# A change to a kernel

A Trainium2 kernel in raw Bass. Each change is traced through the code before it is run; then its result is given, and at the end why.

## The inputs

From the reference program:

~~~python
D_MODEL = 1024
BATCH = 1
SEQ = 512
DEPTH = 1
GDN_HEADS = 8
GDN_DK = 128
GDN_DV = 128
GDN_CONV = 4
CHUNK = 64
SC_WIDTH = D_MODEL
SC_CONV = 3
D_FF_RAW = (8 * D_MODEL + 2) // 3
D_FF = (D_FF_RAW + 255) // 256 * 256
EPS = 1e-6
N_MOD = 6
QK_W = GDN_HEADS * GDN_DK
V_W = GDN_HEADS * GDN_DV
QKV_W = 2 * QK_W + V_W
Q_OFF = 0
K_OFF = Q_OFF + QK_W
V_OFF = K_OFF + QK_W
Z_OFF = V_OFF + V_W
A_OFF = Z_OFF + V_W
BETA_OFF = A_OFF + GDN_HEADS
SCB_OFF = BETA_OFF + GDN_HEADS
SCC_OFF = SCB_OFF + SC_WIDTH
SCX_OFF = SCC_OFF + SC_WIDTH
GA_OFF = SCX_OFF + SC_WIDTH
GB_OFF = GA_OFF + D_MODEL
IN_COLS = GB_OFF + D_MODEL
DEPTH_2 = 2
N_MIXERS = 4
NORM_EPS = 1e-6
ROPE_THETA = 10000.0
HEAD_DIM = 64
NEG_INF = -1e30
POOL_WINDOWS = (2, 4, 8, 16)
POOL_GROUP = D_MODEL // len(POOL_WINDOWS)
DIFF_HEADS = D_MODEL // (2 * HEAD_DIM)
DIFF_SUBLN_EPS = 1e-5
Q_BLOCK = 128
LRU_WIDTH = D_MODEL
LRU_BLOCKS = D_MODEL // HEAD_DIM
LRU_BLOCK_DIM = LRU_WIDTH // LRU_BLOCKS
LRU_CONV = 4
def setup_inputs(seed=0):
    out = dict(first_inputs(seed))
    for name, value in second_inputs(seed + 1).items():
        if name != "x":
            out[name + "_2"] = value
    return out
def setup_inputs(seed=0):
    import zlib
    import numpy as np
    out = dict(_drawn_inputs(seed))
    spreads = {}
    factors = {'norm1_w': 6.455,
     'gdn_norm_w': 64.0,
     'norm2_w': 64.0,
     'diff_lam_q1_2': 4.619,
     'diff_lam_k1_2': 3.298,
     'diff_lam_k2_2': 2.911,
     'ffn_conv_b_2': 4.737,
     'gdn_a_log': 3.138}
    for name, (base, spread) in spreads.items():
        noise = np.random.default_rng([zlib.crc32(name.encode()), seed]).standard_normal(out[name].shape)
        drawn = base * np.exp(spread * noise) if base else spread * noise
        out[name] = jnp.asarray(drawn.astype(out[name].dtype))
    for name, factor in factors.items():
        out[name] = (out[name] * factor).astype(out[name].dtype)
    return out
~~~

## The kernel

This version passes the check below. Parts that the changes do not touch are left out, as marked.

~~~python
from contextlib import ExitStack
import numpy as np
import concourse.bass as bass
from concourse import mybir
F32, F32R, I32 = mybir.dt.float32, mybir.dt.float32r, mybir.dt.int32
ALU = mybir.AluOpType
ACT = mybir.ActivationFunctionType
AX_X = mybir.AxisListType.X
MULT, ADD, SUB = ALU.mult, ALU.add, ALU.subtract
P = 128
T = 512
D = 1024
KD = D // P
NC = T // P
H = 8
FF = 2816
KF = FF // P
UPS = KF // 2
RING = 4
WINDOWS = (2, 4, 8, 16)
# ... lines 21 to 23 left out
EPS = 1e-6
# ... lines 25 to 32 left out
V_BADA, V_BADAF, V_N1, V_N2, V_NF, V_C, V_MIX, V_PSC, V_FIN = 0, 48, 64, 72, 80, 88, 96, 112, 120
V_CONV, V_SCONV, V_GNW, V_SUB = 128, 224, 248, 249
V_FCW = (256, 384)
# ... lines 36 to 42 left out
S_HALF, S_GNW, S_PI2, S_SUB, S_LAM = 0, 1, 2, 3, 4
S_DT = 5
S_MS, S_RSTD, S_KSQ, S_KSS, S_KN = 8, 12, 16, 20, 24
S_EG, S_ELAST, S_ELEFT, S_LEFT, S_OMS, S_ON = 28, 32, 36, 40, 44, 48
S_KB, S_KBEG, S_KDEC, S_G = 52, 56, 60, 64
S_POOL, S_SHSQ, S_SQX = 68, 72, 73
S_OSQ, S_QSQ, S_ADA = 80, 84, 88
S_MAX, S_NEG, S_SUM, S_REC, S_L = 16, 20, 24, 28, 32
W_GAIN, W_CROSS, W_SHIFT, W_SQ = 3, 4, 5, 6
def constants():
# ... lines 53 to 70 left out
    for n in range(NC):
        for g, w in enumerate(WINDOWS):
            first, last = np.maximum(t - w // 2, 0), np.minimum(t + w // 2, T)
            share = (s + P * n >= first) & (s + P * n < last)
            full = share / (last - first).astype(np.float32) - (s + P * n == t)
            lo, hi = band_span(n, g)
            bands[:, n, g, 0:hi - lo] = full[:, lo:hi]
    return tile, masks, bands
def band_span(n, g):
    half = WINDOWS[g] // 2
# ... lines 81 to 84 left out
        self.slot, self.raw = n0 % RING, n0 % 2
        self.before = n0 + step * i
        self.loads = n0 // 2 + (step // 2) * i
    def ahead(self):
        return Tile(self.n0 + RING, self.step, self.i)
class Stage:
    def __init__(self, tile0, tiles, base, banks, times):
        self.tile0, self.tiles, self.base, self.banks, self.times = tile0, tiles, base, banks, times
    def tile(self, t, i):
        return Tile(self.tile0 + t, self.tiles, i) if self.times > 1 else Tile(self.tile0 + t)
    def out(self, j, i):
        b = self.banks[j]
        loop = self.banks.count(b) * i if self.times > 1 else 0
        return b, self.base[b] + self.banks[:j].count(b) + loop
    def after_first(self):
        base = [n + self.banks.count(b) for b, n in enumerate(self.base)]
# ... lines 101 to 104 left out
    def stage(self, tiles, banks, times=1):
        s = Stage(self.tiles, tiles, tuple(self.outs), tuple(banks), times)
        self.tiles += tiles * times
        for b in range(8):
            self.outs[b] += s.banks.count(b) * times
        return s
# ... lines 111 to 130 left out
HEAD_FILL.update(y0=2, v_new0=2, o_turn=4)
# ... lines 132 to 157 left out
def block_kernel(nc, a, out):
    x_kept = nc.dram_tensor("x_kept", (P, KD, T), F32, kind="Internal").ap()
    stream = Stream()
# ... lines 161 to 163 left out
    LAST = stream.stage(12, [0, 1] * 6)
    GATE = stream.stage(8, [0, 1] * 4, 2)
    WO = stream.stage(4, [5, 6, 0, 1], 2)
    UP = [stream.stage(4, [0, 1, 5, 6], UPS)]
    DOWN = [stream.stage(12, [0, 1] * 2, 2)]
    POOLW = stream.stage(2, [5, 6, 0, 1] * 2)
    UP.append(stream.stage(4, [5, 6, 0, 1], UPS))
    DOWN.append(stream.stage(12, [0, 1] * 2, 2))
    ATT_Q = stream.stage(3, [5, 6, 1])
    ATT_0 = stream.stage(3, [0, 1, 0])
    ATT_H = [stream.stage(3, [0, 1, 0] if _h % 2 else [1, 0, 1]) for _h in range(H - 2)]
# ... lines 175 to 185 stand in the diff
    def split_base(r):
# ... lines 187 to 192 stand in the diff
    ctx = ExitStack()
    with ctx:
        place = [(nc.sbuf_base + 511) // 512 * 512]
        def sb(name, shape, dt=F32, at=None):
            size = int(np.prod(shape[1:])) * 4
            off = place[0] if at is None else at
            if at is None:
                place[0] += size
            assert off + size <= nc.sbuf_usable_end, (name, off + size, nc.sbuf_usable_end)
            return nc.alloc_sbuf_tensor_at(name, list(shape), dt, offset=off)
        raw = sb("raw", [P, 2, KD, P])
        w_hi = sb("w_hi", [P, RING, KD, P], F32R)
        w_lo = sb("w_lo", [P, RING, KD, P], F32R)
        x = sb("x", [P, KD, T])
        h_hi_at = place[0]
# ... lines 208 to 214 left out
        vec = sb("vec", [P, 4 * P])
# ... lines 216 to 219 left out
        small = sb("small", [P, 96])
# ... lines 221 to 228 left out
        tmp = sb("tmp", [P, 6, T])
        wide = place[0]
        end = nc.sbuf_usable_end // 512 * 512
        ident, ones = cst[:, C_ID:C_ID + P], cst[:, C_ONE:C_ONE + P]
# ... lines 233 to 257 left out
        act_hi = sb("act_hi", [P, KF, T], F32R, at=wide)
        act_lo = sb("act_lo", [P, KF, T], F32R, at=wide + 2048 * KF)
# ... lines 260 to 264 left out
        at = {n: sb("at_" + n, [P, T], at=wide + 2048 * j) for j, n in enumerate(names)}
        at.update({n: sb("at_" + n, [P, T], at=wide + 4096 * KF + 2048 * j) for j, n in enumerate(("cos", "sin"))})
# ... lines 267 to 269 left out
        at.update({n: sb("at_" + n, [P, T], F32R, at=wide + 2048 * (6 + j)) for j, n in enumerate(split_names)})
        prob = sb("prob", [P, 2, 2, T], at=wide + 2048 * 12)
        a_sb = sb("a_sb", [P, 2, T], at=wide + 2048 * 16)
        at_hi = sb("a_t_hi", [P, NC, T], F32R, at=wide + 2048 * 18)
        at_lo = sb("a_t_lo", [P, NC, T], F32R, at=wide + 2048 * 22)
        ao_hi = sb("ao_hi", [P, H, T], F32R, at=wide + 2048 * 26)
# ... lines 276 to 281 stand in the diff
        y_half, u_half = [ps[0:64, b, 0:2 * P].rearrange("p (n c) -> p n c", n=NC) for b in (4, 6)]
        x_half = ps[0:64, 5, 0:P].rearrange("p (n c) -> p n c", n=NC)
        def part_z(v, p):
            return v[:, T * p:T * p + T]
        def chunks(v):
            return v.rearrange("p (n c) -> p n c", n=NC)
        def part(v, n):
            return v[:, P * n:P * n + P]
        def halves(v, which):
            return v.rearrange("p (n a two c) -> p n a two c", n=NC, a=2, two=2)[:, :, :, which]
        ones_pairs = ones[:, 0:64].rearrange("p (a c) -> p a c", a=2).unsqueeze(1).to_broadcast([P, NC, 2, 32])
# ... lines 293 to 302 left out
        def col4(c):
            return small[:, c:c + NC]
# ... lines 305 to 308 left out
        def col(buf, c):
            return buf[:, c:c + 1] if isinstance(c, int) else buf[:, bass.ds(c, 1)]
# ... lines 311 to 314 left out
        def sem(name):
            return ctx.enter_context(nc.semaphore(name))
        w_landed = [sem("w_landed0"), sem("w_landed1")]
        hi_ready, lo_ready = sem("hi_ready"), sem("lo_ready")
        tile_done = sem("tile_done")
        out_used = {b: sem(f"out_used{b}") for b in (0, 1, 5, 6, 7)}
        cst_in, pack_in, x_in, ab_in = sem("cst_in"), sem("pack_in"), sem("x_in"), sem("ab_in")
        ada_in = [sem(f"ada_in{k}") for k in range(KD)]
        masks_in, x_sq, ada_row, pro_row = sem("masks_in"), sem("x_sq"), sem("ada_row"), sem("pro_row")
        bands_in, pos_in, lam_in_s, out_done = sem("bands_in"), sem("pos_in"), sem("lam_in_s"), sem("out_done")
        pro_pe, pro_act, pro_dve, pro_pool = sem("pro_pe"), sem("pro_act"), sem("pro_dve"), sem("pro_pool")
        x_even, x_odd = sem("x_even"), sem("x_odd")
        ada0_own, ab_act, ab_dve, ab_pe = sem("ada0_own"), sem("ab_act"), sem("ab_dve"), sem("ab_pe")
        mod_ready = sem("mod_ready")
        sq_own, sq_done = sem("sq_own"), sem("sq_done")
        fsq_act, fsq_add = sem("fsq_act"), sem("fsq_add")
        n_pe, n_dve, n_pool, sq_last = sem("n_pe"), sem("n_dve"), sem("n_pool"), sem("sq_last")
        n_t, n_ht, n_hi, h_ready = sem("n_t"), sem("n_ht"), sem("n_hi"), sem("h_ready")
        g_pe, g_dve, g_act, g_pool = sem("g_pe"), sem("g_dve"), sem("g_act"), sem("g_pool")
        cv_act, cv_dve, sc_dve = sem("cv_act"), sem("cv_dve"), sem("sc_dve")
        ada_land = [sem("ada_land0"), sem("ada_land1")]
        ada_own, ada_all = sem("ada_own"), sem("ada_all")
        sc_split, mixed, mix_hi, mix_lo = sem("sc_split"), sem("mixed"), sem("mix_hi"), sem("mix_lo")
        f_act, f_dve, f_hi, f_lo = sem("f_act"), sem("f_dve"), sem("f_hi"), sem("f_lo")
        pl_hi, pl_lo, pl_sq, pl_own = sem("pl_hi"), sem("pl_lo"), sem("pl_sq"), sem("pl_own")
        pl_cross, pl_scaled, pl_sums, pl_mean = sem("pl_cross"), sem("pl_scaled"), sem("pl_sums"), sem("pl_mean")
        pl_rstd, pl_shift, shift_out, pl_z = sem("pl_rstd"), sem("pl_shift"), sem("shift_out"), sem("pl_z")
# ... lines 342 to 349 stand in the diff
        def by_tile(v):
            return v.rearrange("(r p) -> r p", p=P)
        def by_row_tile(v):
            return v.rearrange("j (r p) -> (j r) p", p=P)
        vectors = ((V_C, by_tile(a["c"][0])), (V_BADA, by_tile(a["b_ada"][0])), (V_BADAF, by_tile(a["b_ada_f"])),
                   (V_N1, by_tile(a["norm1_w"][0])), (V_N2, by_tile(a["norm2_w"][0])), (V_NF, by_tile(a["normf_w"])),
                   (V_MIX, by_row_tile(a["mix_norm_2"])), (V_PSC, by_tile(a["pool_scale_2"][0])),
                   (V_FIN, by_tile(a["final_norm_2"])), (V_CONV, by_row_tile(a["gdn_conv_w"][0])),
# ... lines 358 to 366 left out
        w_dn = [rows(w) for w in (a["w_ffn_out"][0], a["ffn_w_down_2"][0], a["ffn_w_down_2"][1])]
# ... lines 368 to 378 left out
        def _(sp):
# ... lines 380 to 451 left out
            with sp.Fori(0, 2) as i:
# ... lines 453 to 455 left out
            with sp.Fori(0, 2) as i:
                for m in range(4):
                    load(WO.tile(m, i), cols(w_o, i * (4 * P) + m * P))
            def feed_forward(f):
                with sp.Fori(0, UPS) as i:
# ... lines 461 to 466 stand in the diff
                            k = min(KD, KF - KD * c)
                            load(DOWN[f].tile(3 * m + c, i), cols(w_dn[f], i * (4 * P) + m * P, KD * c, k), k)
            feed_forward(0)
            for t in range(2):
                tile = POOLW.tile(t, 0)
                sp.wait_ge(lo_ready, tile.before - 1)
                dst = raw[:, tile.raw].rearrange("p (g k e) c -> p (g k) (e c)", g=2, k=2)
                sp.dma_start(dst, pool_w[:, 2 * t:2 * t + 2].rearrange("p g k c -> p (g k) c"))\
                  .then_inc(w_landed[tile.raw], 16)
            sp.wait_ge(tile_done, DOWN[0].tile(9, 1).before + 1)
            sp.dma_start(bands[:], a["const_bands"]).then_inc(bands_in, 16)
            sp.dma_start(pos_i[0:1, :], a["positions_2"].rearrange("(o t) -> o t", o=1)).then_inc(pos_in, 16)
            for n, name in enumerate(("diff_lam_q1_2", "diff_lam_k1_2", "diff_lam_q2_2", "diff_lam_k2_2")):
                sp.dma_start(lam_in[:, n // 2, n % 2], a[name]).then_inc(lam_in_s, 16)
            feed_forward(1)
            for t, which in enumerate((1, 0, 2)):
                load(ATT_Q.tile(t, 0), cols(w_qkv, which * D))
            for h, stage in enumerate([ATT_0] + ATT_H):
                for t, which in enumerate((1, 0, 2)):
                    load(stage.tile(t, 0), cols(w_qkv, (h + 1) * P + which * D))
            for m in range(KD):
                load(ATT_7.tile(m, 0), cols(rows(w_ao), m * P, 0, H - 1), H - 1)
            tile = ATT_WO.tile(0, 0)
            sp.wait_ge(lo_ready, tile.before - 1)
# ... lines 491 to 496 stand in the diff
                    sp.wait_ge(ready, n + 1)
                    sp.dma_start(out_t[:, n, cs], o_tok[:, n, cs]).then_inc(out_done, 16)
            sp.wait_ge(out_done, 16 * KD)
        @block.gpsimd
        def _(pool):
            minus_half = small[:, S_HALF:S_HALF + 1].to_broadcast([P, NC])
# ... lines 503 to 513 left out
            def factor(r):
                pool.wait_ge(n_dve, r + 1)
                nc.gpsimd.tensor_tensor(col4(S_RSTD), col4(S_MS), minus_half, ALU.pow).then_inc(n_pool, 1)
            def sum_seven(stage):
                for m in range(KD - 1):
                    b, before = stage.out(m % 4, m // 4)
                    pool.wait_ge(out_used[b], before + 1)
                    add_square(m)
            pool.wait_ge(pro_dve, 2)
            nc.gpsimd.memset(small[:, S_HALF:S_HALF + 1], -0.5).then_inc(pro_pool, 1)
# ... lines 524 to 532 left out
            def head(h, splits=None):
# ... lines 534 to 564 left out
                nc.gpsimd.tensor_tensor(col4(S_ON), col4(S_OMS), minus_half, ALU.pow).then_inc(g_pool, 1)
# ... lines 566 to 573 left out
            for half in range(2):
                ms = slice(4 * half, 4 * half + 4)
                pool.wait_ge(mixed, 4 * half + 4)
                nc.gpsimd.dma_start(x[:, ms], x_kept[:, ms]).then_inc(x_back[half], 16)
            pool.wait_ge(mix_lo, KD)
            sum_seven(WO)
            factor(N_FFN)
            sum_seven(DOWN[0])
            factor(N_OUT1)
            pool.wait_ge(pl_mean, 1)
            nc.gpsimd.tensor_tensor(col4(S_POOL), col4(S_MS), minus_half, ALU.pow).then_inc(pl_rstd, 1)
            factor(N_FFN0)
            sum_seven(DOWN[1])
            factor(N_ATT)
            def att_head(h):
                pool.wait_ge(t_dve, step(ATT_DVE, "mean", h))
                nc.gpsimd.tensor_tensor(col4(S_ON), col4(S_OMS), minus_half, ALU.pow).then_inc(t_pool, 1)
# ... lines 591 to 598 stand in the diff
                if isinstance(tile.before, int) and tile.before >= N_TILES:
                    return
                act.wait_ge(w_landed[tile.raw], 16 * tile.loads + 16)
                if tile.n0 >= RING:
                    act.wait_ge(tile_done, tile.before - 3)
                nc.scalar.activation(w_hi[:, tile.slot], raw[:, tile.raw], ACT.Copy).then_inc(hi_ready, 1)
            def next_tile(stage, t, i):
                tile = stage.tile(t, i)
                split(tile.ahead())
                act.wait_ge(tile_done, tile.before + 1)
                return stage.out(t, i)
            def weighted(m):
                b, before = DOWN[0].out(m % 4, m // 4)
                act.wait_ge(out_used[b], before + 1)
                nc.scalar.activation(h_hi[:, m], x[:, m], ACT.Copy, scale=col(wsc[:, W_GAIN], m)).then_inc(pl_hi, 1)
                if m >= 3:
                    act.wait_ge(pl_scaled, m - 2)
                nc.scalar.activation(tmp[:, 2 + m % 2] if m else scaled_sq, x[:, m], ACT.Square,
                                     scale=col(wsc[:, 2], m)).then_inc(pl_sq, 1)
            def shifted(m):
                act.wait_ge(n_t, m + 1)
                nc.scalar.activation(x[:, m], tmp[:, 2 + m % 2], ACT.Identity, bias=col(mod, SHF + m)).then_inc(n_ht, 1)
            def shifted_hi(r, shift):
                for m in range(KD):
                    act.wait_ge(n_ht, scaled_base(r) + m + 1)
                    nc.scalar.activation(h_hi[:, m], tmp[:, 2 + m % 4], ACT.Identity, bias=shift(m)).then_inc(n_hi, 1)
            def unnormed_hi(r, gain, m):
                nc.scalar.activation(h_hi[:, m], x[:, m], ACT.Copy, scale=col(vec, gain + m)).then_inc(n_hi, 1)
            def keep_rows(r):
                act.wait_ge(n_pe, 2 * r + 2)
                nc.scalar.activation(sq_tmp[:], bank(3), ACT.Copy).then_inc(rows_out, 1)
            def square(r, m):
                if m >= 6:
                    act.wait_ge(fsq_add, (KD - 2) * DVE_SUMS.index(r) + 1)
                nc.scalar.activation(tmp[:, m % 6], x[:, m], ACT.Square).then_inc(fsq_act, 1)
            def square_last(stage):
# ... lines 635 to 656 stand in the diff
            act.wait_ge(pro_dve, 2)
            act.dma_start(small[0:H, S_DT:S_DT + 1], a["gdn_dt_bias"][0].rearrange("(p o) -> p o", o=1)).then_inc(ab_in, 16)
            act.dma_start(alog[:], a["gdn_a_log"].to_broadcast([P, H])).then_inc(ab_in, 16)
            act.wait_ge(pro_dve, 3)
            nc.scalar.activation(cact[:, 0], vec[:, V_C:V_C + KD], ACT.Tanh, scale=0.5).then_inc(pro_act, 1)
            split(Tile(0))
            split(Tile(1))
            for m in range(1, KD, 2):
                act.wait_ge(pro_pe, m + 2)
                nc.scalar.activation(x[:, m], bank(m), ACT.Copy).then_inc(x_odd, 1)
            for n in range(NC):
                squares = nc.scalar.activation(o_tok[:, n], x_tok[:, n], ACT.Square,
                                               accum_out=small[:, S_SQX + n:S_SQX + n + 1])
            squares.then_inc(x_sq, 1)
            act.wait_ge(pro_row, 1)
            nc.scalar.activation(ada0_sum[0:1, 0:T], bank(4)[0:1], ACT.Copy).then_inc(ada_row, 1)
# ... lines 673 to 676 left out
            def decay_exp():
# ... lines 678 to 680 left out
                nc.scalar.activation(ab[1][:], ab[1][:], ACT.Exp, scale=-1.0).then_inc(ab_act, 1)
                act.wait_ge(ab_in, 32)
                nc.scalar.activation(alog[:], alog[:], ACT.Exp).then_inc(ab_act, 1)
            def conv_tap(stage, t, i, n, hh):
                b, before = stage.out(t, i)
                act.wait_ge(tile_done, stage.tile(t, i).before + 1)
# ... lines 687 to 720 left out
            def head(stage, i, h, late=None):
                more = stage is HEAD
                def ahead(t):
                    split(stage.tile(t, i).ahead())
# ... lines 725 to 732 left out
                for n in range(NC):
                    k_sq = nc.scalar.activation(part(gd["y_t"], n), part(bank(2), n), ACT.Square,
                                                accum_out=small[:, S_KSQ + n:S_KSQ + n + 1])
# ... lines 736 to 751 left out
                for n in range(NC):
                    q_sq = nc.scalar.activation(part(gd["th"], n), part(bank(5), n), ACT.Square, scale=(P * EPS) ** 0.5,
                                                accum_out=small[:, S_QSQ + n:S_QSQ + n + 1])
# ... lines 755 to 792 left out
                for n in range(NC):
                    after_pe(f"o{n}")
                    nc.scalar.activation(part(gd["dia"], n), part(bank(O_BANK[n]), n), ACT.Square,
                                         accum_out=small[:, S_OSQ + n:S_OSQ + n + 1]).then_inc(g_act, 1)
# ... lines 797 to 832 left out
            def rope_tables():
                act.wait_ge(rp_dve, 8)
                nc.scalar.activation(at["sin"][:], tmp[:, 0], ACT.Sin).then_inc(rp_act, 1)
                nc.scalar.activation(tmp[:, 1], tmp[:, 0], ACT.Abs).then_inc(rp_act, 1)
# ... lines 837 to 839 left out
            def feed_forward(f):
                base = 0 if f == 0 else 2 * UPS + 4 * UPS * (f - 1)
                own = 4 * UPS * (f - 1)
                with act.Fori(0, UPS) as i:
                    for j in range(2):
                        if f == 0:
                            b, before = next_tile(UP[f], 2 * j, i)
                            nc.scalar.activation(tmp[:, j], bank(b), ACT.Tanh, scale=0.5).then_inc(f_act, 1)
                        else:
# ... lines 849 to 851 left out
                            nc.scalar.activation(tmp[:, 2 + j], tmp[:, j], ACT.Identity,
                                                 bias=col(vec, 2 * i + (V_FCB + KF * (f - 1) + j)),
                                                 scale=col(vec, 2 * i + (V_FCW[f - 1] + KF + j))).then_inc(f_act, 1)
                            act.wait_ge(f_dve, 4 * i + (own + 2 * j + 2))
                            nc.scalar.activation(tmp[:, j], tmp[:, 2 + j], ACT.Gelu).then_inc(f_act, 1)
                        split(UP[f].tile(2 * j + 1, i).ahead())
                        b, before = UP[f].out(2 * j + 1, i)
                        if f == 0:
                            act.wait_ge(out_used[b], before + 1)
                        else:
                            act.wait_ge(f_gu, 2 * i + (2 * UPS * (f - 1) + j + 1))
# ... lines 863 to 868 stand in the diff
                        square_last(DOWN[f])
                        if f == 1:
                            unnormed_hi(N_ATT, V_MIX + KD, m)
                    split(DOWN[f].tile(n % 12, n // 12).ahead())
                    if f == 0 and n % 3 == 2:
                        weighted(m)
                    if f == 1 and n % 3 == 2 and m < KD - 1:
# ... lines 876 to 885 stand in the diff
            for p in range(2):
                act.wait_ge(pl_shift, p + 1)
                nc.scalar.activation(part_z(shift_z, p), bank(p), ACT.Copy).then_inc(shift_out, 1)
            for m in range(4):
# ... lines 890 to 892 left out
            for n in (2, 3):
                nc.scalar.activation(bands[:, n], bands[:, n], ACT.Copy, scale=small[:, S_POOL + n:S_POOL + n + 1])\
# ... lines 895 to 909 left out
            def rope_swap(stage, t, n):
                act.wait_ge(tile_done, stage.tile(t, 0).before + 1)
# ... lines 912 to 920 left out
            def att_head(stage, h, nxt):
# ... lines 922 to 924 left out
                def exp(q):
# ... lines 926 to 928 left out
                    for c in range(2):
                        s = 2 * (q % 2) + c
                        e = nc.scalar.activation(prob[:, q % 2, c], bank(2 + s), ACT.Exp, bias=small[:, S_NEG + s:S_NEG + s + 1],
                                                 scale=0.125, accum_out=small[:, S_SUM + s:S_SUM + s + 1])
# ... lines 933 to 969 left out
                act.wait_ge(t_dve, step(ATT_DVE, "scale", h))
                nc.scalar.activation(ao_hi[:, h], at["o_n"][:], ACT.Copy).then_inc(t_act, 1)
                if not nxt:
                    split(Tile(after + 8))
            for t, swap in enumerate(("swap", "o_sq")):
                b, before = ATT_Q.out(t, 0)
                act.wait_ge(tile_done, ATT_Q.tile(t, 0).before + 1)
# ... lines 977 to 982 left out
            nc.scalar.activation(at["k_hi"][:], at["rot"][:], ACT.Copy).then_inc(rp_act, 1)
            split(ATT_Q.tile(0, 0).ahead())
            act.wait_ge(rp_dve, ROPE_SETUP + 4)
            nc.scalar.activation(at["q_hi"][:], at["o_n"][:], ACT.Copy).then_inc(rp_act, 1)
            split(ATT_Q.tile(1, 0).ahead())
            act.sem_inc(t_act, 1)
            for h, stage in enumerate([ATT_0] + ATT_H):
                att_head(stage, h, True)
            att_head(ATT_7, H - 1, False)
            for m in range(KD):
                b, before = ATT_WO.out(m, 0)
                act.wait_ge(out_used[b], before + 1)
                unnormed_hi(N_FFN1, V_FFN + KD, m)
                square(N_FFN1, m)
# ... lines 997 to 1003 stand in the diff
                if isinstance(tile.before, int) and tile.before >= N_TILES:
                    return
                dve.wait_ge(hi_ready, tile.before + 1)
                nc.vector.tensor_tensor(w_lo[:, tile.slot], raw[:, tile.raw], w_hi[:, tile.slot].bitcast(F32), SUB)\
                  .then_inc(lo_ready, 1)
            def next_tile(stage, t, i):
                tile = stage.tile(t, i)
                split(tile.ahead())
                dve.wait_ge(tile_done, tile.before + 1)
                return stage.out(t, i)
            def add_square(r, m):
                base = (KD - 2) * DVE_SUMS.index(r)
                dve.wait_ge(fsq_act, KD * DVE_SUMS.index(r) + m + 1)
                if m > 1:
                    dve.wait_ge(fsq_add, base + m - 1)
                nc.vector.tensor_tensor(sq_sum[:], tmp[:, 0] if m == 1 else sq_sum[:], tmp[:, m % 6], ADD).then_inc(fsq_add, 1)
# ... lines 1020 to 1039 left out
            def mean_squares(r):
                dve.wait_ge(n_pe, 2 * r + 1)
                nc.vector.tensor_scalar(col4(S_MS), bank(2)[:, 0:NC], EPS, None, ADD).then_inc(n_dve, 1)
# ... lines 1043 to 1048 left out
            def normed_shift(r, scale, shift, late=None):
                token_factor(r, late)
                def lo(m):
# ... lines 1052 to 1117 left out
            def conv_taps(stage, t, i, n, hh, taps=(1, 2, 3)):
                b, before = stage.out(t, i)
                buf = conv_bufs[n]
# ... lines 1121 to 1180 left out
                def ahead(t):
                    split(stage.tile(t, i).ahead())
# ... lines 1183 to 1392 left out
            sums = ps[0:32, 4, 0:24 * H].rearrange("p (h j b) -> p h j b", h=H, j=6)
# ... lines 1394 to 1456 left out
            def feed_forward(f):
                base = 0 if f == 0 else 2 * UPS + 4 * UPS * (f - 1)
# ... lines 1459 to 1496 left out
                def down():
                    for n in range(KD):
                        m, i = n % 4, n // 4
                        for c in range(2):
                            split(DOWN[f].tile(3 * m + c, i).ahead())
                        last = DOWN[f].tile(3 * m + 2, i)
                        dve.wait_ge(tile_done, last.before + 1)
                        b, before = DOWN[f].out(m, i)
                        if f == 0:
                            nc.vector.scalar_tensor_tensor(x[:, n], bank(b), col(mod, G2 + n), x[:, n], MULT, ADD)\
                              .then_inc(out_used[b], 1)
                            weighted(n, b, before)
                        else:
                            nc.vector.tensor_tensor(x[:, n], x[:, n], bank(b), ADD).then_inc(out_used[b], 1)
                        if f == 1:
                            dve.wait_ge(out_used[b], before + 1)
                            unnormed_lo(N_ATT, V_MIX + KD, n)
                        if n < KD - 1:
                            split(last.ahead())
                def weighted(m, b, before):
                    dve.wait_ge(out_used[b], before + 1)
                    if m:
                        dve.wait_ge(pl_cross, m)
                        nc.vector.scalar_tensor_tensor(cross, x[:, m], col(wsc[:, W_CROSS], m), cross, MULT, ADD).then_inc(pl_cross, 1)
                    else:
                        nc.vector.tensor_scalar(cross, x[:, m], col(wsc[:, W_CROSS], m), None, MULT).then_inc(pl_cross, 1)
                    if m == KD - 1:
                        mean_squares(N_OUT1)
                    weighted_lo(m)
                def weighted_lo(m):
                    dve.wait_ge(pl_hi, m + 1)
                    nc.vector.scalar_tensor_tensor(h_lo[:, m], x[:, m], col(wsc[:, W_GAIN], m), h_hi[:, m].bitcast(F32), MULT, SUB)\
                      .then_inc(pl_lo, 1)
                    if m:
                        dve.wait_ge(pl_sq, m + 1)
                        if m > 1:
                            dve.wait_ge(pl_scaled, m - 1)
# ... lines 1534 to 1540 stand in the diff
            dve.wait_ge(pos_in, 16)
            nc.vector.tensor_copy(pos_f[32:33], pos_i[0:1]).then_inc(rp_dve, 1)
            def z_out(n, p):
                if n < NC - 1:
                    dve.wait_ge(pl_z, (NC - 1) * p + n + 1)
                else:
                    dve.wait_ge(tile_done, POOLW.tile(p, 0).before + 1)
                dve.wait_ge(shift_out, p + 1)
                nc.vector.scalar_tensor_tensor(part_z(z_tok[:, n], p), bank(Z_BANK[n, p]), small[:, S_RSTD + n:S_RSTD + n + 1],
                                               part_z(shift_z, p), MULT, ADD).then_inc(z_ready, 1)
            def outer(m):
                if m >= 2:
                    dve.wait_ge(n_ht, scaled_base(N_OUT1) + m - 1)
                nc.vector.scalar_tensor_tensor(tmp[:, 2 + m % 2], x[:, m], col(wsc[:, 2], m), bank(3), MULT, MULT).then_inc(n_t, 1)
            dve.wait_ge(n_pe, 2 * N_OUT1 + 2)
            dve.wait_ge(n_pool, N_OUT1 + 1)
# ... lines 1557 to 1571 left out
            nc.vector.tensor_scalar(ms, ms, 0.0, EPS, ALU.max, ADD).then_inc(pl_mean, 1)
# ... lines 1573 to 1639 left out
            def att_head(stage, h, nxt):
# ... lines 1641 to 1705 left out
                dve.wait_ge(t_pe, step(ATT_PE, "sums", h))
                nc.vector.tensor_scalar(col4(S_OMS), bank(7)[:, 0:NC], SUBLN_EPS, None, ADD).then_inc(t_dve, 1)
# ... lines 1708 to 1716 left out
                dve.wait_ge(t_act, step(ATT_ACT, "hi", h))
# ... lines 1718 to 1724 left out
            for h, stage in enumerate([ATT_0] + ATT_H):
                att_head(stage, h, True)
            att_head(ATT_7, H - 1, False)
            def attended_in(m):
                b, before = ATT_WO.out(m, 0)
                if m < KD - 1:
                    dve.wait_ge(wo_out, m + 1)
                else:
                    dve.wait_ge(tile_done, ATT_WO.tile(0, 0).before + 1)
                nc.vector.tensor_tensor(x[:, m], x[:, m], bank(b), ADD).then_inc(out_used[b], 1)
# ... lines 1735 to 1746 stand in the diff
                b, before = out
                if not (isinstance(before, int) and before == 0):
                    pe.wait_ge(out_used[b], before)
                return b
            def term(dst, tile, k, hi, lo, first, last):
                nc.tensor.matmul(dst, w_hi[:, tile.slot, k], hi, start=first, stop=False)
                nc.tensor.matmul(dst, w_hi[:, tile.slot, k], lo, start=False, stop=False)
                return nc.tensor.matmul(dst, w_lo[:, tile.slot, k], hi, start=False, stop=last)
            def quarter(stage, t, j, i, q):
                tile = stage.tile(t, i)
                if q == 0:
                    pe.wait_ge(lo_ready, tile.before + 1)
                    open_out(stage.out(j, i))
                for k in (2 * q, 2 * q + 1):
                    last = term(bank(stage.banks[j]), tile, k, h_hi[:, k], h_lo[:, k], k == 0, k == KD - 1)
                if q == 3:
                    last.then_inc(tile_done, 1)
            def product(stage, t, i, hi, lo):
                tile = stage.tile(t, i)
                pe.wait_ge(lo_ready, tile.before + 1)
                b = open_out(stage.out(t, i))
                for k in range(KD):
                    last = term(bank(b), tile, k, hi[:, k], lo[:, k], k == 0, k == KD - 1)
                last.then_inc(tile_done, 1)
            def turn(dst, src, n_rows=P):
                return nc.tensor.transpose(dst, src, ident[0:n_rows, 0:n_rows])
            def product_group(outs, hi, lo, ready, together=KD, between=None):
                pairs = []
                for stage, t in outs:
                    tile = stage.tile(t, 0)
                    pe.wait_ge(lo_ready, tile.before + 1)
                    pairs.append((tile, open_out(stage.out(t, 0))))
                for k in range(together):
                    pe.wait_ge(ready[0], ready[1] + k + 1)
                    for tile, b in pairs:
                        last = term(bank(b), tile, k, hi[:, k], lo[:, k], k == 0, k == KD - 1)
                        if k == KD - 1:
                            last.then_inc(tile_done, 1)
                for n, (tile, b) in enumerate(pairs):
                    if between is not None and n < 2:
                        between(n)
                    for k in range(together, KD):
                        if n == 0:
                            pe.wait_ge(ready[0], ready[1] + k + 1)
                        last = term(bank(b), tile, k, hi[:, k], lo[:, k], False, k == KD - 1)
# ... lines 1792 to 1797 left out
            def sums(r, between=None):
                if r in POOL_SUMS:
                    pe.wait_ge(sq_done, (KD - 1) * (POOL_SUMS.index(r) + 1))
                else:
                    pe.wait_ge(fsq_add, (KD - 2) * (DVE_SUMS.index(r) + 1))
                for n in range(NC):
                    nc.tensor.matmul(bank(2)[:, n:n + 1], part(sq_sum, n), inv_d_col, start=n == 0, stop=False, skip_group_check=True)
                if between is not None:
                    between(0)
                if r in POOL_SUMS:
                    pe.wait_ge(sq_last, POOL_SUMS.index(r) + 1)
                else:
                    pe.wait_ge(fsq_act, KD * (DVE_SUMS.index(r) + 1))
                last_sq = tmp[:, 5 if r in POOL_SUMS else (KD - 1) % 6]
                for n in range(NC):
                    s = nc.tensor.matmul(bank(2)[:, n:n + 1], part(last_sq, n), inv_d_col, start=False, stop=True, skip_group_check=True)
                s.then_inc(n_pe, 1)
# ... lines 1815 to 1998 left out
            def feed_forward(f, r):
# ... lines 2000 to 2006 left out
                def down(m, i):
                    b = open_out(DOWN[f].out(m, i))
                    for c in range(3):
                        tile = DOWN[f].tile(3 * m + c, i)
                        pe.wait_ge(lo_ready, tile.before + 1)
                        pe.wait_ge(f_lo, KF * f + min(KD * (c + 1), KF))
                        for k in range(min(KD, KF - KD * c)):
                            n = KD * c + k
                            last = term(bank(b), tile, k, act_hi[:, n], act_lo[:, n], n == 0, n == KF - 1)
                        last.then_inc(tile_done, 1)
                if f < 2:
                    with pe.Fori(0, 2) as i:
# ... lines 2019 to 2035 stand in the diff
                tile = POOLW.tile(p, 0)
                pe.wait_ge(lo_ready, tile.before + 1)
                if p:
                    b7, before7 = DOWN[0].out(3, 1)
                    pe.wait_ge(out_used[b7], before7 + 1)
                else:
                    b6, before6 = DOWN[0].out(2, 1)
                    pe.wait_ge(out_used[b6], before6 + 1)
                for g in (0, 1):
                    for k in (0, 1):
# ... lines 2046 to 2048 left out
                        last = z_term(dst, tile, g, k, rows_hi, rows_lo)
                last.then_inc(pl_shift, 1)
# ... lines 2051 to 2056 left out
            def z_piece(n, p):
# ... lines 2058 to 2064 left out
                for g in (0, 1):
                    for k in (0, 1):
                        c = 4 * p + 2 * g + k
                        dst = bank(Z_BANK[n, p])[:, 2 * P * g:2 * P * g + 2 * P]
                        last = z_term(dst, tile, g, k, part(h_hi[:, c], n), part(h_lo[:, c], n))
# ... lines 2070 to 2088 left out
            for m in range(KD):
# ... lines 2090 to 2092 left out
                for n in range(NC):
                    lo, hi = band_span(n, g)
                    last = nc.tensor.matmul(bank(b)[:, lo:hi], part(z_tok[:, n], m), bands[:, n, g, 0:hi - lo],
# ... lines 2096 to 2106 left out
            def last_projection(m):
                tile = ATT_WO.tile(0, 0)
                b = open_out(ATT_WO.out(m, 0))
                last = term(bank(b), tile, m, ao_hi[:, H - 1], ao_lo[:, H - 1], True, True)
                last.then_inc(wo_out if m < KD - 1 else tile_done, 1)
            def projection(m, k):
# ... lines 2113 to 2118 left out
                last = term(bank(ATT_7.banks[m]), tile, k, ao_hi[:, k], ao_lo[:, k], k == 0, k == H - 2)
# ... lines 2120 to 2126 left out
            def att_head(stage, h, nxt):
# ... lines 2128 to 2171 left out
                fill("sums")
# ... lines 2173 to 2175 left out
            for h, stage in enumerate([ATT_0] + ATT_H):
                att_head(stage, h, True)
            att_head(ATT_7, H - 1, False)
            pe.wait_ge(lo_ready, ATT_WO.tile(0, 0).before + 1)
            pe.wait_ge(t_dve, step(ATT_DVE, "lo", H - 1))
# ... lines 2181 to 2188 stand in the diff
    from concourse import mybir as _mybir
    from concourse.bass_utils import run_bass_kernel_spmd as _run
    nc = _bacc.Bacc("TRN2", target_bir_lowering=False, num_devices=1)
    arrays = {name: _np.ascontiguousarray(v) for name, v in inputs.items() if _np.size(v)}
    tile, masks, bands = constants()
    arrays.update(const_tile=tile, const_masks=masks, const_bands=bands)
    aps = {name: nc.dram_tensor(name, v.shape, _mybir.dt.from_np(v.dtype), kind="ExternalInput").ap()
           for name, v in arrays.items()}
    out = nc.dram_tensor("out", (1, T, D), F32, kind="ExternalOutput").ap()
# ... lines 2198 to 2200 left out
~~~

## The check

Each version is built for the chip and then run in the instruction-level simulator with its race detector on. The run must end, and the outputs must be finite and agree with the reference within bounds. A version can fail by a data race, a semaphore race, a deadlock, NaN or inf, wrong values, a read of memory that it has not written, or a refusal by the build. The simulator fills memory that was never written with NaN and refuses most reads of bytes that still belong to an earlier tile.

## Change 1, to the kernel above

~~~diff
--- before.py
+++ after.py
@@ -175,11 +175,11 @@
     ATT_7 = stream.stage(8, [1, 0] * 4)
     ATT_WO = stream.stage(1, [1, 0] * 4)
     UP.append(stream.stage(4, [5, 6, 0, 1], UPS))
-    DOWN.append(stream.stage(12, [0, 1] * 2, 2))
+    TOK_DOWN = stream.stage(KF, [])
     N_TILES = stream.tiles
-    N_MIX, N_FFN, N_OUT1, N_FFN0, N_ATT, N_FFN1, N_OUT2 = range(7)
+    N_MIX, N_FFN, N_OUT1, N_FFN0, N_ATT, N_FFN1 = range(6)
     SPLIT_NORMS = (N_MIX, N_FFN, N_FFN0, N_ATT, N_FFN1)
-    POOL_SUMS = (N_FFN, N_OUT1, N_ATT, N_OUT2)
+    POOL_SUMS = (N_FFN, N_OUT1, N_ATT)
     DVE_SUMS = (N_FFN0, N_FFN1)
     SCALED_NORMS = (N_MIX, N_FFN, N_OUT1)
     LATE_NORMS = (N_FFN0, N_ATT, N_FFN1)
@@ -187,6 +187,8 @@
         return KD * SPLIT_NORMS.index(r)
     def scaled_base(r):
         return KD * SCALED_NORMS.index(r)
+    TOK_BANK = ((2, 3, 4, 7), (5, 6, 0, 1))
+    TOGETHER = 3
     AB_LINKS = 26
     O_BANK = (3, 5, 3, 5)
     Z_BANK = {(0, 0): 4, (1, 0): 7, (2, 0): 5, (3, 0): 6, (0, 1): 0, (1, 1): 1, (2, 1): 4, (3, 1): 7}
@@ -276,6 +278,7 @@
         ao_lo = sb("ao_lo", [P, H, T], F32R, at=wide + 2048 * 34)
         lam_in = masks[0:1, 0:2].rearrange("o c (e d) -> o c e d", e=2)
         o_tok = sb("o_tok", [P, NC, D], at=h_hi_at)
+        fin_gain = sb("fin_gain", [P, D], at=h_hi_at + 16384)
         ps = ctx.enter_context(nc.psum_tensor("ps", [P, 8, T], F32))
         def bank(b):
             return ps[:, b, :]
@@ -342,8 +345,9 @@
         z_ready, bands_ready = sem("z_ready"), sem("bands_ready")
         t_pe, t_dve, t_act, t_pool = sem("t_pe"), sem("t_dve"), sem("t_act"), sem("t_pool")
         rp_pe, rp_act, rp_dve = sem("rp_pe"), sem("rp_act"), sem("rp_dve")
-        fin_pe, fin_act, fin_x = sem("fin_pe"), sem("fin_act"), sem("fin_x")
-        fin_half, fin_dve, rows_out, rope_rows = sem("fin_half"), sem("fin_dve"), sem("rows_out"), sem("rope_rows")
+        fin_pe, fin_sq, fin_gain_in = sem("fin_pe"), sem("fin_sq"), sem("fin_gain_in")
+        fin_own, fin_wide, fin_ms, fin_rstd = sem("fin_own"), sem("fin_wide"), sem("fin_ms"), sem("fin_rstd")
+        fin_dve, fin_act, rows_out, rope_rows = sem("fin_dve"), sem("fin_act"), sem("rows_out"), sem("rope_rows")
         f_gu = sem("f_gu")
         wo_out, pl_out = sem("wo_out"), sem("pl_out")
         x_saved, x_back = sem("x_saved"), [sem("x_back0"), sem("x_back1")]
@@ -461,6 +465,8 @@
                     for j in range(2):
                         load(UP[f].tile(2 * j, i), cols(w_up[f], i * (2 * P) + j * P))
                         load(UP[f].tile(2 * j + 1, i), cols(w_up[f], i * (2 * P) + (FF + j * P)))
+                if f == 2:
+                    return
                 with sp.Fori(0, 2) as i:
                     for m in range(4):
                         for c in range(3):
@@ -491,6 +497,15 @@
             sp.dma_start(raw[:, tile.raw], w_ao[(H - 1) * P:H * P, :].rearrange("p (m c) -> p m c", c=P))\
               .then_inc(w_landed[tile.raw], 16)
             feed_forward(2)
+            for t in range(KF):
+                tile, half, pair = TOK_DOWN.tile(t, 0), t // UPS, t % UPS
+                if t == 7:
+                    sp.wait_ge(tile_done, TOK_DOWN.tile0)
+                    sp.dma_start(fin_gain[:], a["final_norm_2"].rearrange("(o d) -> o d", o=1).to_broadcast([P, D]))\
+                      .then_inc(fin_gain_in, 16)
+                sp.wait_ge(lo_ready, tile.before - 1)
+                sp.dma_start(raw[:, tile.raw].rearrange("p (k e) c -> p k (e c)", k=2),
+                             w_dn[2][:, 2 * pair:2 * pair + 2, T * half:T * half + T]).then_inc(w_landed[tile.raw], 16)
             for n in range(NC):
                 for half, ready in enumerate((fin_dve, fin_act)):
                     cs = slice(T * half, T * half + T)
@@ -591,8 +606,10 @@
             for h in range(H):
                 att_head(h)
             factor(N_FFN1)
-            sum_seven(DOWN[2])
-            factor(N_OUT2)
+            for n in range(NC):
+                pool.wait_ge(fin_ms, n + 1)
+                nc.gpsimd.tensor_tensor(small[:, S_RSTD + n:S_RSTD + n + 1], small[:, S_MS + n:S_MS + n + 1],
+                                        small[:, S_HALF:S_HALF + 1], ALU.pow).then_inc(fin_rstd, 1)
         @block.scalar
         def _(act):
             def split(tile):
@@ -635,22 +652,27 @@
                 b, before = stage.out(3, 1)
                 act.wait_ge(out_used[b], before + 1)
                 nc.scalar.activation(tmp[:, 5], x[:, KD - 1], ACT.Square).then_inc(sq_last, 1)
-            def final_weighted(m):
-                if m >= 4:
-                    act.wait_ge(fin_pe, m - 3)
-                b, before = DOWN[2].out(m % 4, m // 4)
-                act.wait_ge(out_used[b], before + 1)
-                nc.scalar.activation(tmp[:, m % 4], x[:, m], ACT.Copy, scale=col(vec, V_FIN + m)).then_inc(fin_x, 1)
-            def first_half():
-                act.wait_ge(fin_pe, 4)
+            def out_squares(half, n):
+                if half == 0:
+                    act.wait_ge(tile_done, TOK_DOWN.tile(UPS - 1, 0).before + 1)
+                else:
+                    act.wait_ge(fin_pe, n + 1)
+                c = (S_OSQ, S_QSQ)[half] + n
+                nc.scalar.activation(tmp[:, n], bank(TOK_BANK[half][n]), ACT.Square, accum_out=small[:, c:c + 1]).then_inc(fin_sq, 1)
+            def scaled_half(n):
+                act.wait_ge(fin_wide, NC + n + 1)
+                act.wait_ge(fin_rstd, n + 1)
+                nc.scalar.activation(o_tok[:, n, T:2 * T], o_tok[:, n, T:2 * T], ACT.Copy,
+                                     scale=small[:, S_RSTD + n:S_RSTD + n + 1]).then_inc(fin_act, 1)
+            def token_down():
+                for t in range(KF):
+                    split(TOK_DOWN.tile(t, 0).ahead())
+                    if t == UPS:
+                        for n in range(NC):
+                            out_squares(0, n)
                 for n in range(NC):
-                    nc.scalar.activation(o_tok[:, n, 0:T], bank(3 + n), ACT.Copy).then_inc(fin_half, 1)
-            def second_half():
-                act.wait_ge(fin_pe, KD)
-                act.wait_ge(n_pool, N_OUT2 + 1)
-                for n in range(NC):
-                    nc.scalar.activation(o_tok[:, n, T:2 * T], bank(3 + n), ACT.Copy, scale=small[:, S_RSTD + n:S_RSTD + n + 1])\
-                      .then_inc(fin_act, 1)
+                    out_squares(1, n)
+                    scaled_half(n)
             act.dma_start(cst[:], a["const_tile"]).then_inc(cst_in, 16)
             for first, src in vectors[:9]:
                 act.dma_start(pack[first % P:first % P + src.shape[0], first // P, :], src).then_inc(pack_in, 16)
@@ -863,6 +885,9 @@
                         nc.scalar.activation(dyn(act_hi, 2 * i + j), tmp[:, 4 + j], ACT.Copy).then_inc(f_hi, 1)
                 if f == 1:
                     rope_tables()
+                if f == 2:
+                    token_down()
+                    return
                 for n in range(24):
                     m = n // 3
                     if n == 23:
@@ -876,10 +901,6 @@
                         b, before = DOWN[f].out(m % 4, m // 4)
                         act.wait_ge(out_used[b], before + 1)
                         unnormed_hi(N_ATT, V_MIX + KD, m)
-                    if f == 2 and n % 3 == 2:
-                        final_weighted(m)
-                        if m == 4:
-                            first_half()
             act.wait_ge(mod_ready, 5)
             shifted_hi(N_FFN, lambda m: col(mod, SH2 + m))
             feed_forward(0)
@@ -997,7 +1018,6 @@
             split(ATT_WO.tile(0, 0).ahead())
             keep_rows(N_FFN1)
             feed_forward(2)
-            second_half()
         @block.vector
         def _(dve):
             def split(tile):
@@ -1534,7 +1554,36 @@
                         nc.vector.tensor_tensor(scaled_sq, scaled_sq, tmp[:, 2 + m % 2], ADD).then_inc(pl_scaled, 1)
                 if f == 1:
                     rope_tables()
-                down()
+                if f == 2:
+                    token_down()
+                else:
+                    down()
+            def token_down():
+                def wide(half, n):
+                    if half == 0:
+                        dve.wait_ge(tile_done, TOK_DOWN.tile(UPS - 1, 0).before + 1)
+                    else:
+                        dve.wait_ge(fin_pe, n + 1)
+                    cs = slice(T * half, T * half + T)
+                    nc.vector.tensor_tensor(o_tok[:, n, cs], bank(TOK_BANK[half][n]), fin_gain[:, cs], MULT).then_inc(fin_wide, 1)
+                for t in range(KF):
+                    split(TOK_DOWN.tile(t, 0).ahead())
+                    if t == UPS:
+                        dve.wait_ge(fin_gain_in, 16)
+                        for n in range(NC):
+                            wide(0, n)
+                        dve.wait_ge(fin_sq, NC)
+                        nc.vector.tensor_scalar(col4(S_OMS), col4(S_OSQ), 1.0 / D, EPS, MULT, ADD).then_inc(fin_own, 1)
+                for n in range(NC):
+                    wide(1, n)
+                    dve.wait_ge(fin_sq, NC + n + 1)
+                    dve.wait_ge(fin_own, 1)
+                    nc.vector.scalar_tensor_tensor(small[:, S_MS + n:S_MS + n + 1], small[:, S_QSQ + n:S_QSQ + n + 1], 1.0 / D,
+                                                   small[:, S_OMS + n:S_OMS + n + 1], MULT, ADD).then_inc(fin_ms, 1)
+                    dve.wait_ge(fin_wide, n + 1)
+                    dve.wait_ge(fin_rstd, n + 1)
+                    nc.vector.tensor_scalar(o_tok[:, n, 0:T], o_tok[:, n, 0:T], small[:, S_RSTD + n:S_RSTD + n + 1], None, MULT)\
+                      .then_inc(fin_dve, 1)
             normed_shift(N_FFN, lambda m: col(wsc[:, 1], m), lambda m: col(mod, SH2 + m), WO.tile(3, 1).ahead())
             feed_forward(0)
             split(DOWN[0].tile(11, 1).ahead())
@@ -1735,12 +1784,6 @@
             unnormed(N_FFN1, V_FFN + KD, attended_in, (ATT_WO.tile(0, 0).ahead(),))
             dve.wait_ge(rows_out, 3)
             feed_forward(2)
-            mean_squares(N_OUT2)
-            dve.wait_ge(n_pool, N_OUT2 + 1)
-            dve.wait_ge(fin_half, NC)
-            for n in range(NC):
-                nc.vector.tensor_scalar(o_tok[:, n, 0:T], o_tok[:, n, 0:T], small[:, S_RSTD + n:S_RSTD + n + 1], None, MULT)\
-                  .then_inc(fin_dve, 1)
         @block.tensor
         def _(pe):
             def open_out(out):
@@ -2019,17 +2062,42 @@
                         for m in range(4):
                             down(m, i)
                 else:
-                    for n in range(KD):
-                        down(n % 4, n // 4)
-                        if n:
-                            final_turn(n - 1)
-            def final_turn(m):
-                pe.wait_ge(fin_x, m + 1)
-                if m == 4:
-                    pe.wait_ge(fin_half, NC)
-                for n in range(NC):
-                    t = turn(part(bank(3 + n), m % 4), part(tmp[:, m % 4], n))
-                t.then_inc(fin_pe, 1)
+                    token_down()
+            def token_down():
+                def token_terms(half, n, pair):
+                    tile, b = TOK_DOWN.tile(UPS * half + pair, 0), TOK_BANK[half][n]
+                    w = [buf[:, tile.slot].rearrange("p (k e) c -> p k (e c)", k=2) for buf in (w_hi, w_lo)]
+                    for e in range(2):
+                        k = 2 * pair + e
+                        hi, lo = part(act_hi[:, k], n), part(act_lo[:, k], n)
+                        nc.tensor.matmul(bank(b), hi, w[0][:, e], start=False, stop=False, skip_group_check=True)
+                        nc.tensor.matmul(bank(b), lo, w[0][:, e], start=False, stop=False, skip_group_check=True)
+                        last = nc.tensor.matmul(bank(b), hi, w[1][:, e], start=False, stop=k == KF - 1, skip_group_check=True)
+                    return last
+                def ready(half, pair):
+                    pe.wait_ge(lo_ready, TOK_DOWN.tile(UPS * half + pair, 0).before + 1)
+                    pe.wait_ge(f_lo, 2 * KF + 2 * pair + 2)
+                for half in range(2):
+                    for b in TOK_BANK[half]:
+                        if half:
+                            pe.wait_ge(out_used[b], TOK_DOWN.base[b])
+                    for n, b in enumerate(TOK_BANK[half]):
+                        for m in range(4):
+                            nc.tensor.matmul(part(bank(b), m), part(x[:, 4 * half + m], n), ident, start=m == 0, stop=False,
+                                             is_transpose=True, skip_group_check=True)
+                    apart = UPS - TOGETHER if half else UPS
+                    for pair in range(apart):
+                        ready(half, pair)
+                        for n in range(NC):
+                            last = token_terms(half, n, pair)
+                        last.then_inc(tile_done, 1)
+                    if half:
+                        for pair in range(apart, UPS):
+                            ready(half, pair)
+                        for n in range(NC):
+                            for pair in range(apart, UPS):
+                                last = token_terms(half, n, pair)
+                            last.then_inc(fin_pe, 1)
             norm(N_FFN)
             feed_forward(0, N_FFN)
             def shift_products(p):
@@ -2181,8 +2249,6 @@
             for m in range(KD):
                 last_projection(m)
             feed_forward(2, N_FFN1)
-            sums(N_OUT2)
-            final_turn(KD - 1)
 def kernel(**inputs):
     import numpy as _np
     import concourse.bacc as _bacc
~~~

### Trace

1. Hunks in order.
- Stream: `DOWN[2]` becomes `TOK_DOWN`, 22 tiles with no banks; `N_OUT2` leaves the norm list and `POOL_SUMS`.
- `TOK_BANK = ((2, 3, 4, 7), (5, 6, 0, 1))`, `TOGETHER = 3`.
- New `fin_gain` [128, 1024] at `h_hi_at + 16384`.
- Semaphores: `fin_x`, `fin_half` go; `fin_sq`, `fin_gain_in`, `fin_own`, `fin_wide`, `fin_ms`, `fin_rstd` arrive.
- SP: `feed_forward(2)` returns before the down loads; 22 new loads into `raw`, and the `fin_gain` DMA at t = 7.
- Pool: four `pow` operations from `S_MS` into `S_RSTD`.
- ACT: `out_squares` reads `bank(TOK_BANK[half][n])`, writes `tmp[:, n]` and `S_OSQ`/`S_QSQ`; `scaled_half` scales `o_tok`; old final code and its calls removed.
- DVE: `wide` reads `bank(TOK_BANK[half][n])`, writes `o_tok`; mean-square arithmetic; old tail removed.
- PE: `token_down`, transposes of `x` plus accumulating matmuls; `sums(N_OUT2)` and `final_turn` removed.

2. Loads and shapes. UPS = 11, so t = 0 is half 0, pair 0; t = 11 is half 1, pair 0; t = 21 is half 1, pair 10, row tiles 20:22, columns 512:1024. The destination `p (k e) c -> p k (e c)` with k = 2 is [128, 2, 512], matching the source slice. PE views `w_hi[:, tile.slot]` the same way. `sp.wait_ge(lo_ready, tile.before - 1)` holds the load until tile before − 2, the previous user of that raw slot, has been split on both engines, so raw reuse is closed.

3. Ring counts. Let t0 = `TOK_DOWN.tile0`. The split of tile t0 + t + 4 waits for `tile_done` ≥ t0 + t + 1. The last real tile is t0 + 21 (t = 17), needing t0 + 18; t ≥ 18 returns at `N_TILES`. PE increments `tile_done` 11 times in half 0 and `apart` = 11 − 3 = 8 times in half 1, reaching t0 + 19. Can the joint `ready` for pairs 8, 9, 10 block? They are tiles t0 + 19..21, in three different slots, needing t0 + 16..18, reached after pairs 4..6 of half 1. No cycle arises here. `f_lo` ≥ 44 + 2·pair + 2 peaks at 66 = 3·KF.

4. `fin_gain`. `o_tok` is 4 × 1024 × 4 = 16384 bytes, so `fin_gain` starts just past the `h_hi` region. The lines allocating what lies there are left out. The DMA waits for `tile_done` ≥ t0, that is all UP[2] products finished, and DVE waits `fin_gain_in` ≥ 16 before the first `wide`. The read is ordered after the write.

5. PE accumulation. Per bank, m = 0 has `start=True`, clearing the bank's bits; m = 1..3 overwrite columns 128m onward; fp32 transposes set bits, and the terms then add over all 512 columns. The four banks of a half are distinct, so no group clears another. Half 1 waits `out_used[b]` ≥ `TOK_DOWN.base[b]` for 5, 6, 0, 1. Half 0 has no wait for banks 2, 3, 4, 7. Their last printed readers, `mean_squares` on bank 2 and `keep_rows` on bank 3, sit before splits that UP[2] products wait on; the rest of `feed_forward` on PE is left out.

6. Readers of the banks, half 0. At t = UPS = 11, ACT runs `split`, then `out_squares(0, n)`, whose only wait is `act.wait_ge(tile_done, TOK_DOWN.tile(UPS - 1, 0).before + 1)`, t0 + 11. It reads all of banks 2, 3, 4, 7 in turn. DVE at t = 11 runs its `split`, which waits `hi_ready` for tile t0 + 15, then `fin_gain_in`, then `wide(0, n)` with the same `tile_done` wait, reading banks 2, 3, 4, 7. Does any line order the two reads of one bank? `hi_ready` comes from ACT's split, issued before `out_squares(0, 0)`, so it orders DVE only after the split. `dve.wait_ge(fin_sq, NC)` stands after the four `wide` calls. ACT waits on `fin_wide` only in `scaled_half`, later. Both engines are thus released by nearly the same event: ACT starts on bank 2 as its split ends, DVE one subtraction later, and both walk the four banks, all 128 partitions, unordered.

7. Half 1. `out_squares(1, 0)` waits `fin_pe` ≥ 1 and reads bank 5. `wide(1, 0)` waits `fin_pe` ≥ 1 and reads bank 5. Both engines are idle at that wait, their splits finished, and start on the same increment. For n = 1 (bank 6): ACT passes `scaled_half(0)` after `fin_rstd` ≥ 1, DVE passes its own `fin_rstd` ≥ 1 wait, and both wait `fin_pe` ≥ 2. The same holds for n = 3, bank 1, at `fin_pe` ≥ 4. `act.wait_ge(fin_wide, NC + n + 1)` follows the square, and `dve.wait_ge(fin_sq, NC + n + 1)` follows `wide`. The Trainium skill, "PSUM — Partial Sum Buffer", states that two different engines on one bank and quadrant at once raise `PSUM_COLLISION`, a ScalarE read against a VectorE read included, with wrong data for the readers. The removed code had ACT alone read banks 3..6. This is a bank conflict with no closing line.

8. Arithmetic and chains. `S_OMS` = sum₀/D + EPS after `fin_sq` ≥ 4; `S_MS + n` = sum₁/D + `S_OMS + n` after `fin_sq` ≥ 5 + n and `fin_own` ≥ 1. Pool waits `fin_ms` ≥ n + 1; both scalers wait `fin_rstd`. For n = 0: square gives `fin_sq` 5, `wide` gives `fin_wide` 5, then `fin_ms` 1, `fin_rstd` 1, and both halves scale. The chain has no cycle. Squares are of the unweighted value, the gain enters in `wide`, so the values follow the RMS norm.

9. Remaining writes. `tmp[:, n]` is written by `out_squares(0, n)` and again by `out_squares(1, n)` on ACT. For n ≥ 1 the `fin_rstd` wait implies `fin_sq` ≥ 4. For n = 0, ACT's later splits wait for `w_landed`, behind `lo_ready` of DVE splits after t = 11, which follow `dve.wait_ge(fin_sq, NC)`; that closes it. `o_tok` overwrites the `h_hi` bytes after t0 + 11, when the UP products are done. `wide` has one PSUM tensor input, which is legal. The output DMAs wait `fin_dve` and `fin_act` ≥ n + 1, each incremented four times.

10. Weighing. Counts, shapes and arithmetic hold, and no deadlock shows. The ACT and DVE reads of the same PSUM bank are unordered on every schedule, first at bank 2 after `tile_done` = t0 + 11, and again in half 1, where one `fin_pe` increment releases both. The remaining doubt is whether the detector counts two reads as a conflict. The forecast is a failure by PSUM bank conflict.

Verdict before the run: it fails with a data race (chance of passing: 22 in 100).

### Result

The version failed with a data race.

~~~text
PsumBankConflict: PSUM bank conflict (core 0): DVE READ(ps) and the earlier Activation READ(ps) both use PSUM bank 2, partitions 0-31, and nothing orders them: the earlier instruction is Activation instruction #1129 and engine DVE is only synchronized with Activation instructions through #1128.
Prior Instruction I-3098 : ACT Activation wait:S[tile_done]>=323 out=[dt.float32@tmp_72_set:[[3072, 128], [1, 512]], dt.float32@small_64_set+80:[[96, 128], [1, 1]]] in=[dt.float32@ps_set+1024:[[4096, 128], [1, 512]], 0, 1, 0] func=ActivationFunctionType.Square  update:S[fin_sq]++1
Current Instruction I-5701 : DVE TensorTensor wait:S[tile_done]>=323 out=[dt.float32@o_tok_138_set:[[4096, 128], [1, 512]]] in=[dt.float32@ps_set+1024:[[4096, 128], [1, 512]], dt.float32@fin_gain_139_set:[[1024, 128], [1, 512]]] op=AluOpType.mult  update:S[fin_wide]++1
~~~

## Trying a fix

Steps 6 and 7 found this: `wide(0, 0)` (I-5701) and `out_squares(0, 0)` (I-3098) both read bank 2, released only by `tile_done` >= 323. Step 7 names the same slip in half 1. Each `wide` must wait for its bank's square; one line covers both halves.

~~~diff
--- before.py
+++ after.py
@@ -1566,4 +1566,5 @@
                         dve.wait_ge(fin_pe, n + 1)
                     cs = slice(T * half, T * half + T)
+                    dve.wait_ge(fin_sq, NC * half + n + 1)
                     nc.vector.tensor_tensor(o_tok[:, n, cs], bank(TOK_BANK[half][n]), fin_gain[:, cs], MULT).then_inc(fin_wide, 1)
                 for t in range(KF):
~~~

`fin_sq` rises once per square in ACT order, so counts 1 to 4 and 5 to 8 name the eight banks in turn. No square waits for the `wide` of its own bank; ACT reaches `fin_wide` only in `scaled_half`, after the square, so no cycle forms. The remaining risk is a fault the early stop hid, such as the transpose-seeded accumulation or reuse of left-out buffers. A pass is likely. Chance of passing: 83 in 100.

The patched version passed the check.

The run confirms that one `fin_sq` wait in `wide` closes the fault; it was not run on a chip. It rules out overlap of the two reads of one bank; the later `fin_sq` waits and the older waits in `wide` are now redundant. "released only by `tile_done` >= 323" is false: ACT's split at t = 11 already waits for `tile_done` >= 324, and on DVE the wait for that split's `hi_ready` and `dve.wait_ge(fin_gain_in, 16)` both precede `wide(0, 0)`. Half 1 was not tested alone. Squares waiting on `fin_wide` would be another place.

## Why change 1 failed

The rule is stated by the Trainium skill, "PSUM — Partial Sum Buffer": two engines on one bank and quadrant at once collide, read against read included. On a chip an overlap raises `PSUM_COLLISION`, status 1004, and the readers mostly get wrong data, so a run there can be spoiled too. The final code that the change removed had no such pair: there only ACT read `bank(3 + n)`.

The trace in hindsight. Step 6 decided it: the shared wait, `hi_ready` ordering DVE only after the split, bank 2 first. The result settles step 10's doubt: two reads by different engines count as a conflict. The half 1 conflicts of step 7 are not reported, since the message names only bank 2; the patched version orders them with `fin_sq` counts 5 to 8. Step 5 names printed readers for banks 2 and 3 only, though the attention code also reads banks 4 and 7 in printed lines: `bank(2 + s)` on ACT and `bank(7)[:, 0:NC]` on DVE. Step 4 left what lies under `fin_gain`, and step 5 the rest of the earlier uses of banks 2, 3, 4, 7, to left-out lines; the patched version keeps both places unchanged, which clears them for the simulator only.

To carry over. When a change lets two different engines access one PSUM bank in the same 32-partition quadrant, reads included, check that one access is ordered after the other's completion, by a direct wait or a chain of waits; a shared wait on the producing matmul orders neither against the other.
